# A change to a kernel

A Trainium2 kernel in raw Bass. Each change is traced through the code before it is run; then its result is given, and at the end why.

## The inputs

From the reference program:

~~~python
D_MODEL = 1024
BATCH = 1
SEQ = 512
DEPTH = 1
CHUNK = 64
N_META = 16
BLOCK = 128
N_MIXERS = 3
POOL_WINDOWS = (2, 4, 8, 16)
N_POOL_GROUPS = len(POOL_WINDOWS)
POOL_GROUP = D_MODEL // N_POOL_GROUPS
SWA_HEAD_DIM = 64
SWA_Q_HEADS = D_MODEL // SWA_HEAD_DIM
SWA_KV_HEADS = 2
SWA_WINDOW = 128
SWA_WINDOW_CHUNKS = SWA_WINDOW // CHUNK
DIFF_HEAD_DIM = 64
DIFF_HEADS = D_MODEL // (2 * DIFF_HEAD_DIM)
DIFF_EPS = 1e-5
N_EXPERTS = 32
TOP_K = 4
D_EXPERT = D_MODEL
SWIGLU_ALPHA = 1.702
SWIGLU_LIMIT = 7.0
MOE_BLOCK = 128
DEEPNORM_ALPHA = (2 * DEPTH) ** 0.25
DEEPNORM_BETA = (8 * DEPTH) ** -0.25
LN_EPS = 1e-5
N_POOL_LAYERS = len(range(0, DEPTH, N_MIXERS))
N_SWA_LAYERS = len(range(1, DEPTH, N_MIXERS))
N_DIFF_LAYERS = len(range(2, DEPTH, N_MIXERS))
kernel_name = "hybrid_pool_swa_diff_moe_trunk"
F32 = jnp.float32
~~~

The reference program's inputs, by name, type and shape:

~~~text
x: float32 [1, 512, 1024]
meta_tokens: float32 [16, 1024]
pool_w: float32 [1, 4, 256, 256]
pool_scale: float32 [1, 1024]
swa_wqkv: float32 [0, 1024, 1280]
swa_bqkv: float32 [0, 1280]
swa_wo: float32 [0, 1024, 1024]
swa_bo: float32 [0, 1024]
swa_sinks: float32 [0, 16]
diff_wqkv: float32 [0, 1024, 3072]
diff_wo: float32 [0, 1024, 1024]
diff_lambda: float32 [0, 4, 64]
diff_subln_g: float32 [0, 128]
router_w: float32 [1, 32, 1024]
router_b: float32 [1, 32]
moe_wgu: float32 [1, 32, 1024, 2048]
moe_bgu: float32 [1, 32, 2048]
moe_wd: float32 [1, 32, 1024, 1024]
moe_bd: float32 [1, 32, 1024]
ln_g: float32 [1, 2, 1024]
ln_b: float32 [1, 2, 1024]
~~~

## The kernel

This version passes the check below. Parts that the changes do not touch are left out, as marked.

~~~python
from contextlib import ExitStack
import numpy as np
import concourse.bass as bass
from concourse import mybir
P = 128
SEQ, D, META = 512, 1024, 16
NT = SEQ // P
KD = D // P
WINDOWS = (2, 4, 8, 16)
NG = len(WINDOWS)
GW = D // NG
E, TOPK, F = 32, 4, 1024
BANK = 512
NB = 3
ALPHA = 2.0 ** 0.25
LN_EPS = 1e-5
LIMIT, SWISH = 7.0, 1.702
EP = E + 1
BQ = 2 * F // 4
# ... lines 20 to 53 stand in the diff
            return ctx.enter_context(nc.sbuf_tensor(name, shape, dt))
        def sem(name):
            return ctx.enter_context(nc.semaphore(name))
        h1_dram = nc.dram_tensor("h1_rows", [SEQ, D], F32, kind="Internal").ap()
        acc_dram = nc.dram_tensor("acc_rows", [SEQ + P, D], F32, kind="Internal").ap()
        gub_dram = nc.dram_tensor("gu_bias_parts", [NB, E, 2 * F], BF16, kind="Internal").ap()
        db_dram = nc.dram_tensor("d_bias_parts", [NB, E, D], BF16, kind="Internal").ap()
# ... lines 61 to 74 stand in the diff
        var = sb("var", [P, NT])
# ... lines 76 to 84 stand in the diff
        topf = sb("topf", [P, NT, 8])
# ... lines 86 to 93 stand in the diff
        value = sb("value", [P, NT, EP, 2])
        tri16 = sb("tri16", [P, P], BF16)
        ones16 = sb("ones16", [P, P], BF16)
# ... lines 97 to 124 stand in the diff
        ps_t = ctx.enter_context(nc.psum_tensor("ps_t", [P, 2, BANK], F32))
        x_landed = [sem(f"x_landed{t}") for t in range(NT)]
        consts_landed = sem("consts_landed")
# ... lines 128 to 146 left out
        h1_stored = sem("h1_stored")
        acc_stored = sem("acc_stored")
# ... lines 149 to 153 left out
        bias_stored = sem("bias_stored")
        zeros_set = sem("zeros_set")
        small_cast = sem("small_cast")
# ... lines 157 to 159 left out
        chosen_ready = sem("chosen_ready")
        ranked = sem("ranked")
# ... lines 162 to 170 stand in the diff
        db_used = sem("db_used")
        hot_step = sem("hot_step")
        hot_used = sem("hot_used")
# ... lines 174 to 180 stand in the diff
        y_free = sem("y_free")
# ... lines 182 to 188 stand in the diff
        x_tables = sem("x_tables")
        x_step = sem("x_step")
# ... lines 191 to 196 left out
        x_turned = sem("x_turned")
        x_xt = sem("x_xt")
# ... lines 199 to 204 left out
        x_hturned = sem("x_hturned")
        x_ht = sem("x_ht")
# ... lines 207 to 210 left out
        wide2_landed = sem("wide2_landed")
# ... lines 212 to 223 left out
        def turn(dst, src):
            for k in range(KD):
                last = nc.tensor.transpose(dst[:, k // 4, (k % 4) * P:(k % 4 + 1) * P],
                                           src[:, k * P:(k + 1) * P], ident)
            return last
        def gate_up_bias():
            for n in range(4):
                last = nc.tensor.matmul(ps_gu[:, n, :], three16[:], gu_bias[:, n * BANK:(n + 1) * BANK],
                                        start=True, stop=False)
            return last
        def gate_up(k):
            for n in range(4):
# ... lines 236 to 241 stand in the diff
                                        start=True, stop=False)
            return last
        def down(k):
            for n in range(2):
# ... lines 246 to 251 stand in the diff
            return last
        block = ctx.enter_context(nc.Block())
        @block.sync
        def _(sp):
# ... lines 256 to 261 stand in the diff
                sp.dma_start(gu_ring[:, k, :], wgu_v[e, :, k, :]).then_inc(gu_landed[k], 16)
            def load_wd(e, k2):
                sp.dma_start(wd_ring[:, 2 * k2:2 * k2 + 2, :], wd_v[e, :, 2 * k2:2 * k2 + 2, :])\
                    .then_inc(wd_landed[k2], 16)
            def load_gu_bias(e):
# ... lines 267 to 276 stand in the diff
            load_d_bias(0)
# ... lines 278 to 301 stand in the diff
                sp.wait_ge(x_tables, 1)
                for j in range(MORE):
                    with sp.Fori(0, E) as e:
# ... lines 305 to 321 left out
        def _(act):
# ... lines 323 to 326 left out
            act.dma_start(brow[:, BQ:], bd[0].rearrange("e (q n) -> (e q) n", q=4)).then_inc(biases_landed, 16)
            act.dma_start(wide[:, 1, :], ln_g[0, 0].partition_broadcast(P)).then_inc(wide_landed, 16)
            act.dma_start(wide[:, 2, :], ln_b[0, 0].partition_broadcast(P)).then_inc(wide_landed, 16)
            act.dma_start(rwt[:], router_wt.rearrange("(k p) e -> p k e", p=P)).then_inc(router_landed, 16)
# ... lines 331 to 340 stand in the diff
                    if t >= 2:
                        act.wait_ge(mixed, t - 1)
                    copy_turned(turned[:, t % 2], ps_gu[:, 2 * (t % 2):2 * (t % 2) + 2, :])\
# ... lines 344 to 354 left out
            for t in range(NT):
# ... lines 356 to 360 left out
                copy_turned(turned[:, t % 2], ps_gu[:, 2 * (t % 2):2 * (t % 2) + 2, :]).then_inc(h1_copied, 1)
                nc.scalar.activation(z[:, t, :], h1[:, t, :], ACT.Copy, scale=ALPHA).then_inc(h1_scaled, 1)
# ... lines 363 to 393 stand in the diff
            largest = act.value_load(most[0:1, 0:1], min_val=0, max_val=SEQ)
            with act.If(largest > P):
                act.wait_ge(x_tables, 1)
                with act.Fori(0, NX) as n:
                    need = act.value_load(over_i[0:1, bass.ds(n, 1)], min_val=0, max_val=1)
# ... lines 399 to 409 stand in the diff
                act.wait_ge(last_var, t + 1)
                nc.scalar.activation(std[:, t:t + 1], var[:, t:t + 1], ACT.Sqrt).then_inc(last_std, 1)
        @block.gpsimd
        def _(pool):
            nc.gpsimd.memset(prev[:], 0.0).then_inc(meta_cleared, 1)
            nc.gpsimd.memset(gu_bias[:], 0.0).then_inc(zeros_set, 1)
            nc.gpsimd.memset(d_bias[:], 0.0).then_inc(zeros_set, 1)
            pool.sem_inc(y_free, 1)
# ... lines 418 to 430 stand in the diff
                pool.wait_ge(gained, t + 1)
                nc.gpsimd.tensor_tensor(h1[:, t, :], h1[:, t, :], wide[:, 2, :], ALU.add).then_inc(h1_ready, 1)
            pool.wait_ge(h1_stored, 16 * NT)
            pool.wait_ge(h1_scaled, NT)
            pool.wait_ge(gidx_ready, 3)
            gather().then_inc(xg_landed, 16)
# ... lines 437 to 460 stand in the diff
            with pool.If(largest > P):
                pool.wait_ge(x_tables, 1)
                pool.sem_inc(x_free, 1)
# ... lines 464 to 477 left out
            for t in range(NT):
                pool.wait_ge(last_gained, t + 1)
                nc.gpsimd.tensor_tensor(h1[:, t, :], h1[:, t, :], wide[:, 2, :], ALU.add).then_inc(last_ready, 1)
        @block.vector
        def _(dve):
# ... lines 483 to 491 stand in the diff
            dve.wait_ge(biases_landed, 32)
            nc.vector.tensor_copy(bpart[:, 0, :], brow).then_inc(bias_step, 1)
            dve.wait_ge(bias_step, 1)
            nc.vector.tensor_tensor(bres, brow, bpart[:, 0, :], ALU.subtract).then_inc(bias_step, 1)
# ... lines 496 to 578 left out
            dve.wait_ge(ranked, 1)
            nc.vector.scalar_tensor_tensor(out=place[:, :, 0:E],
                                           in0=ps_y[:, 1, 0:NT * E].rearrange("p (t e) -> p t e", t=NT), scalar=1.0,
                                           in1=chosen[:], op0=ALU.add, op1=ALU.mult).then_inc(place_ready, 1)
# ... lines 583 to 650 stand in the diff
                for j in range(MORE):
                    nc.vector.tensor_scalar(over[:, j * E:(j + 1) * E], count[:], float(P * (j + 1)), None, ALU.is_gt)\
# ... lines 653 to 687 left out
            for t in range(NT + 1):
# ... lines 689 to 698 left out
                if t >= 1:
                    dve.wait_ge(last_std, t)
                    inverse_root(t - 1, last_rstd)
                    nc.vector.tensor_scalar(h1[:, t - 1, :], xin[:, t - 1, :], mv[:, t - 1, 0:1], rstd[:, t - 1:t],
                                            ALU.subtract, ALU.mult).then_inc(last_normed, 1)
                    dve.wait_ge(last_normed, t)
                    nc.vector.tensor_tensor(h1[:, t - 1, :], h1[:, t - 1, :], wide[:, 1, :], ALU.mult)\
# ... lines 706 to 712 stand in the diff
                    pe.wait_ge(meta_landed, 16)
                if t >= 2:
                    pe.wait_ge(pooled_copied, t - 1)
# ... lines 716 to 722 stand in the diff
                last.then_inc(pooled, 1)
            def mix_rows(t):
# ... lines 725 to 728 left out
                dst = (ps_y if t % 2 == 0 else ps_t)[:].rearrange("p b n -> p (b n)")
                for g in range(NG):
                    for k in range(2):
                        last = nc.tensor.matmul(dst[:, g * GW:(g + 1) * GW], turned[:, t % 2, 2 * g + k, :],
# ... lines 733 to 758 left out
            for t in range(NT):
                dst = rank[:, t * E:(t + 1) * E]
# ... lines 761 to 763 left out
            for t in range(NT):
                last = nc.tensor.matmul(ps_t[:, 1, 0:E], ones16[:], chosen16[:, t, :], start=(t == 0),
                                        stop=(t == NT - 1))
            last.then_inc(ranked, 1)
            listed = ps_t[:, 0, 0:2]
            pe.wait_ge(hot_step, 2)
            pe.wait_ge(logits_read, NT)
# ... lines 771 to 829 stand in the diff
                with pe.Fori(0, NX) as n:
                    need = pe.value_load(over_i[0:1, bass.ds(n, 1)], min_val=0, max_val=1)
                    with pe.If(need > 0):
                        q = pe.value_load(seq_i[0:1, bass.ds(n, 1)], min_val=1, max_val=NX)
# ... lines 834 to 840 stand in the diff
                        for k in range(KD):
# ... lines 842 to 860 stand in the diff
    nc = bacc.Bacc("TRN2", target_bir_lowering=False, num_devices=1)
# ... lines 862 to 869 left out
~~~

## The check

Each version is built for the chip and then run in the instruction-level simulator with its race detector on. The run must end, and the outputs must be finite and agree with the reference within bounds. A version can fail by a data race, a semaphore race, a deadlock, NaN or inf, wrong values, a read of memory that it has not written, or a refusal by the build. The simulator fills memory that was never written with NaN and refuses most reads of bytes that still belong to an earlier tile.

## Change 1, to the kernel above

~~~diff
--- before.py
+++ after.py
@@ -20,34 +20,59 @@
 ABSENT = 4096
 MORE = SEQ // P - 1
 NX = MORE * E
-F32, BF16, I32, U32 = mybir.dt.float32, mybir.dt.bfloat16, mybir.dt.int32, mybir.dt.uint32
+F32, F32R, BF16 = mybir.dt.float32, mybir.dt.float32r, mybir.dt.bfloat16
+I32, U32 = mybir.dt.int32, mybir.dt.uint32
 ALU, ACT, AX = mybir.AluOpType, mybir.ActivationFunctionType, mybir.AxisListType
-C_ID, C_BAND = 0, P
-C_SLOT = C_BAND + NG * 2 * P
+GU, DN = 0, 1
+UNITS = [(GU, k) for k in range(KD)] + [(DN, j) for j in range(KD // 2)]
+WHOLE = [(GU, 2), (GU, 5), (DN, 1)]
+SPLIT = [u for u in UNITS if u not in WHOLE]
+RING = 3
+SG, SA = sum(u[0] == GU for u in SPLIT), len(SPLIT)
+WG, WA = len(UNITS[:KD]) - SG, len(WHOLE)
+UW = 2 * F
+assert SA % RING == 0 and (GU, KD - 1) in SPLIT and (DN, KD // 2 - 1) in SPLIT
+def nth(e, unit):
+    like, gates_up, both = (SPLIT, SG, SA) if unit in SPLIT else (WHOLE, WG, WA)
+    i = like.index(unit)
+    if isinstance(e, int) and e == 0:
+        return i
+    if isinstance(e, int) and e == E:
+        return gates_up + both * (E - 1) + i - gates_up
+    return e * both + (gates_up - both + i)
+def ring_slot(e, unit):
+    i = SPLIT.index(unit)
+    if isinstance(e, int) and e in (0, E):
+        return (nth(e, unit)) % RING
+    return (SG + i) % RING
+C_ID = 0
+C_SLOT = C_ID + P
 C_EXP = C_SLOT + P
-C_TRI = C_EXP + E
-C_ONE3 = C_TRI + P
-C_TOK = C_ONE3 + P
+C_TOK = C_EXP + E
 C_SPARE = C_TOK + NT
 C_ALL = C_SPARE + 1
+M_BAND = 0
+M_TRI = M_BAND + NG * 2 * P
+M_ONE3 = M_TRI + P
+M_ALL = M_ONE3 + P
 def shape_constants():
-    c = np.zeros((P, C_ALL), np.float32)
+    c, m = np.zeros((P, C_ALL), np.float32), np.zeros((P, M_ALL), np.float32)
     i = np.arange(P)
+    s, t = i[:, None], i[None, :]
     c[:, C_ID:C_ID + P] = np.eye(P)
-    s, t = i[:, None], i[None, :]
+    c[:, C_SLOT:C_SLOT + P] = i + 1
+    c[:, C_EXP:C_EXP + E] = np.arange(E)
+    c[:, C_TOK:C_TOK + NT] = i[:, None] + P * np.arange(NT) - ABSENT
+    c[:, C_SPARE] = SEQ + i
     for g, win in enumerate(WINDOWS):
         own = ((s <= t) & (s > t - win)) / win - (s == t)
         before = (s - P > t - win) / win
-        at = C_BAND + g * 2 * P
-        c[:, at:at + P], c[:, at + P:at + 2 * P] = own, before
-    c[:, C_SLOT:C_SLOT + P] = i + 1
-    c[:, C_EXP:C_EXP + E] = np.arange(E)
-    c[:, C_TRI:C_TRI + P] = s < t
-    c[:NB, C_ONE3:C_ONE3 + P] = 1
-    c[:, C_TOK:C_TOK + NT] = i[:, None] + P * np.arange(NT) - ABSENT
-    c[:, C_SPARE] = SEQ + i
-    return c
-def trunk(nc, x, meta, consts, pool_w, pool_scale, router_wt, router_b, wgu, bgu, wd, bd, ln_g, ln_b, out):
+        at = M_BAND + g * 2 * P
+        m[:, at:at + P], m[:, at + P:at + 2 * P] = own, before
+    m[:, M_TRI:M_TRI + P] = s < t
+    m[:NB, M_ONE3:M_ONE3 + P] = 1
+    return c, m
+def trunk(nc, x, meta, consts, masks, pool_w, pool_scale, router_wt, router_b, wgu, bgu, wd, bd, ln_g, ln_b, out):
     ctx = ExitStack()
     with ctx:
         def sb(name, shape, dt=F32):
@@ -61,14 +86,6 @@
         cst = sb("cst", [P, C_ALL])
         gu_ring = sb("gu_ring", [P, KD, 2 * F])
         wd_ring = sb("wd_ring", [P, KD, D])
-        xin = sb("xin", [P, NT, D])
-        prev = sb("prev", [P, D])
-        turned = sb("turned", [P, 2, KD, P])
-        pw = sb("pw", [P, NG * 2, GW])
-        z = sb("z", [P, NT, D])
-        h1 = sb("h1", [P, NT, D])
-        wide = sb("wide", [P, 3, D])
-        rwt = sb("rwt", [P, KD, E])
         rb = sb("rb", [P, E])
         stats = sb("stats", [P, NT, 2, 6])
         mv = sb("mv", [P, NT, 2])
@@ -76,9 +93,6 @@
         std = sb("std", [P, NT])
         rstd = sb("rstd", [P, NT])
         fix = sb("fix", [P, NT])
-        brow = z[:, 2, 0:BQ + D // 4]
-        bres = z[:, 3, 0:BQ + D // 4]
-        bpart = sb("bpart", [P, NB, BQ + D // 4], BF16)
         logit = sb("logit", [P, NT, E])
         top = sb("top", [P, NT, 8])
         topi = sb("topi", [P, NT, 8], U32)
@@ -86,8 +100,6 @@
         gexp = sb("gexp", [P, NT, TOPK])
         gsum = sb("gsum", [P, NT])
         gates = sb("gates", [P, NT, TOPK])
-        pick = xin[:, 0, 0:NT * TOPK * E].rearrange("p (t k e) -> p t k e", t=NT, k=TOPK)
-        pickg = xin[:, 1, 0:NT * TOPK * E].rearrange("p (t k e) -> p t k e", t=NT, k=TOPK)
         chosen = sb("chosen", [P, NT, E])
         chosen16 = sb("chosen16", [P, NT, E], BF16)
         place = sb("place", [P, NT, EP])
@@ -97,28 +109,51 @@
         three16 = sb("three16", [P, P], BF16)
         count = sb("count", [1, E])
         most = sb("most", [1, 1], I32)
-        hot = xin[:, 3, 0:NT * P].rearrange("p (t s) -> p t s", t=NT)
+        hot = sb("hot", [P, NT, P])
         val = sb("val", [P, NT, 2])
         slot = sb("slot", [P, EP, 2])
         gidx = sb("gidx", [P, 1], I32)
         sidx_all = sb("sidx_all", [P, EP], I32)
         sidx = sb("sidx", [P, 1], I32)
-        xg = h1[:, 0, :]
-        xt = h1[:, 2, :].rearrange("p (k n) -> p k n", n=P)
-        gate = z[:, 0, :]
-        sig = z[:, 1, :]
-        up = z[:, 2, :]
-        hid = z[:, 3, :]
-        ht = h1[:, 3, :].rearrange("p (k n) -> p k n", n=P)
-        y = h1[:, 1, :]
         gu_bias = sb("gu_bias", [P, 2 * F], BF16)
         d_bias = sb("d_bias", [P, D], BF16)
-        place_x = xin[:, 2, 0:NT * NX].rearrange("p (t n) -> p t n", t=NT)
+        place_x = sb("place_x", [P, NT, NX])
         over = sb("over", [1, NX])
         seq_f = sb("seq_f", [1, NX])
         over_i = sb("over_i", [1, NX], I32)
         seq_i = sb("seq_i", [1, NX], I32)
         slot_x = sb("slot_x", [P, 2])
+        with ExitStack() as early:
+            def sb_early(name, shape, dt=F32):
+                return early.enter_context(nc.sbuf_tensor(name, shape, dt))
+            xin = sb_early("xin", [P, NT, D])
+            wide = sb_early("wide", [P, 3, D])
+            prev = sb_early("prev", [P, D])
+            pw = sb_early("pw", [P, NG * 2, GW])
+            msk = sb_early("msk", [P, M_ALL])
+            turned = sb_early("turned", [P, 2, KD, P])
+            bpart = sb_early("bpart", [P, NB, BQ + D // 4], BF16)
+            rwt = sb_early("rwt", [P, KD, E])
+            z = sb_early("z", [P, NT, D])
+            h1 = sb_early("h1", [P, NT, D])
+        brow, bres = z[:, 2, 0:BQ + D // 4], z[:, 3, 0:BQ + D // 4]
+        pick = turned[:, 0].rearrange("p k n -> p (k n)")[:, 0:NT * TOPK * E]\
+            .rearrange("p (t k e) -> p t k e", t=NT, k=TOPK)
+        pickg = turned[:, 0].rearrange("p k n -> p (k n)")[:, NT * TOPK * E:]\
+            .rearrange("p (t k e) -> p t k e", t=NT, k=TOPK)
+        high = sb("high", [P, RING, UW], F32R)
+        low = sb("low", [P, RING, UW], F32R)
+        xt_high = sb("xt_high", [P, KD, P], F32R)
+        xt_low = sb("xt_low", [P, KD, P], F32R)
+        ht_high = sb("ht_high", [P, KD, P], F32R)
+        ht_low = sb("ht_low", [P, KD, P], F32R)
+        xt = sb("xt", [P, KD, P])
+        ht = sb("ht", [P, KD, P])
+        gate = sb("gate", [P, F])
+        sig = sb("sig", [P, F])
+        up = sb("up", [P, F])
+        xg = sb("xg", [P, D])
+        y = sb("y", [P, D])
         ident = cst[:, C_ID:C_ID + P]
         ps_gu = ctx.enter_context(nc.psum_tensor("ps_gu", [P, 4, BANK], F32))
         ps_y = ctx.enter_context(nc.psum_tensor("ps_y", [P, 2, BANK], F32))
@@ -162,9 +197,11 @@
         place_ready = sem("place_ready")
         most_ready = sem("most_ready")
         gu_landed = [sem(f"gu_landed{k}") for k in range(KD)]
-        gu_used = sem("gu_used")
         wd_landed = [sem(f"wd_landed{k}") for k in range(KD // 2)]
-        wd_used = sem("wd_used")
+        high_ready = sem("high_ready")
+        low_ready = sem("low_ready")
+        split_used = sem("split_used")
+        whole_used = sem("whole_used")
         gub_landed = sem("gub_landed")
         gub_used = sem("gub_used")
         db_landed = sem("db_landed")
@@ -174,7 +211,9 @@
         gidx_ready = sem("gidx_ready")
         xg_landed = sem("xg_landed")
         xg_turned = sem("xg_turned")
-        xt_ready = sem("xt_ready")
+        xt_high_ready = sem("xt_high_ready")
+        xt_low_ready = sem("xt_low_ready")
+        xt_whole_ready = sem("xt_whole_ready")
         act_step = sem("act_step")
         gate_ready = sem("gate_ready")
         up_ready = sem("up_ready")
@@ -182,7 +221,9 @@
         sig_ready = sem("sig_ready")
         hid_ready = sem("hid_ready")
         hid_turned = sem("hid_turned")
-        ht_ready = sem("ht_ready")
+        ht_high_ready = sem("ht_high_ready")
+        ht_low_ready = sem("ht_low_ready")
+        ht_whole_ready = sem("ht_whole_ready")
         y_ready = sem("y_ready")
         sidx_ready = sem("sidx_ready")
         rows_added = sem("rows_added")
@@ -236,6 +277,15 @@
                 last = nc.tensor.matmul(ps_gu[:, n, :], xt[:, k, :], gu_ring[:, k, n * BANK:(n + 1) * BANK],
                                         start=False, stop=(k == KD - 1))
             return last
+        def gate_up_parts(k, s):
+            for n in range(4):
+                cols = slice(n * BANK, (n + 1) * BANK)
+                nc.tensor.matmul(ps_gu[:, n, :], xt_high[:, k, :], high[:, s, cols], start=False, stop=False)
+                nc.tensor.matmul(ps_gu[:, n, :], xt_high[:, k, :], low[:, s, cols], start=False, stop=False)
+            for n in range(4):
+                last = nc.tensor.matmul(ps_gu[:, n, :], xt_low[:, k, :], high[:, s, n * BANK:(n + 1) * BANK],
+                                        start=False, stop=(k == KD - 1))
+            return last
         def down_bias():
             for n in range(2):
                 last = nc.tensor.matmul(ps_y[:, n, :], three16[:], d_bias[:, n * BANK:(n + 1) * BANK],
@@ -246,6 +296,22 @@
                 last = nc.tensor.matmul(ps_y[:, n, :], ht[:, k, :], wd_ring[:, k, n * BANK:(n + 1) * BANK],
                                         start=False, stop=(k == KD - 1))
             return last
+        def down_parts(j, s):
+            for k in (2 * j, 2 * j + 1):
+                for n in range(2):
+                    at = (k % 2) * D + n * BANK
+                    nc.tensor.matmul(ps_y[:, n, :], ht_high[:, k, :], high[:, s, at:at + BANK],
+                                     start=False, stop=False)
+                    nc.tensor.matmul(ps_y[:, n, :], ht_high[:, k, :], low[:, s, at:at + BANK],
+                                     start=False, stop=False)
+                for n in range(2):
+                    at = (k % 2) * D + n * BANK
+                    last = nc.tensor.matmul(ps_y[:, n, :], ht_low[:, k, :], high[:, s, at:at + BANK],
+                                            start=False, stop=(k == KD - 1))
+            return last
+        def raw(unit):
+            kind, i = unit
+            return gu_ring[:, i, :] if kind == GU else wd_ring[:, 2 * i:2 * i + 2, :].rearrange("p k n -> p (k n)")
         def list_slots(bank):
             for t in range(NT):
                 last = nc.tensor.matmul(bank, hot[:, t, :], val[:, t, :], start=(t == 0), stop=(t == NT - 1))
@@ -256,6 +322,7 @@
             for t in range(NT):
                 sp.dma_start(xin[:, t, :], x[0, t * P:(t + 1) * P, :]).then_inc(x_landed[t], 16)
                 if t == 0:
+                    sp.dma_start(msk[:], masks).then_inc(consts_landed, 16)
                     sp.dma_start(cst[:], consts).then_inc(consts_landed, 16)
             sp.dma_start(pw[:], pool_w[0].rearrange("g (k p) n -> p (g k) n", p=P)).then_inc(pw_landed, 16)
             def load_gu(e, k):
@@ -267,10 +334,15 @@
                 sp.dma_start(gu_bias[0:NB, :], gub_dram[:, e, :]).then_inc(gub_landed, 16)
             def load_d_bias(e):
                 sp.dma_start(d_bias[0:NB, :], db_dram[:, e, :]).then_inc(db_landed, 16)
+            def reuse(e, unit):
+                if unit in SPLIT:
+                    sp.wait_ge(low_ready, nth(e, unit) + 1)
+                else:
+                    sp.wait_ge(whole_used, nth(e, unit) + 1)
             for k in range(KD):
                 load_gu(0, k)
-            for k2 in range(KD // 2):
-                load_wd(0, k2)
+            for j in range(KD // 2):
+                load_wd(0, j)
             sp.wait_ge(bias_stored, 32 * NB)
             sp.wait_ge(zeros_set, 2)
             load_gu_bias(0)
@@ -278,24 +350,30 @@
             sp.wait_ge(gub_used, 1)
             load_gu_bias(1)
             for k in range(KD):
-                sp.wait_ge(gu_used, k + 1)
+                reuse(0, (GU, k))
                 load_gu(1, k)
-            with sp.Fori(2, E) as e:
-                sp.wait_ge(db_used, e - 1)
-                load_d_bias(e - 1)
-                for k2 in range(KD // 2):
-                    sp.wait_ge(wd_used, (e - 2) * (KD // 2) + (k2 + 1))
-                    load_wd(e - 1, k2)
+            def ahead(e):
                 sp.wait_ge(gub_used, e)
                 load_gu_bias(e)
                 for k in range(KD):
-                    sp.wait_ge(gu_used, (e - 1) * KD + (k + 1))
+                    reuse(e - 1, (GU, k))
                     load_gu(e, k)
+                sp.wait_ge(db_used, e - 1)
+                load_d_bias(e - 1)
+                for j in range(KD // 2):
+                    reuse(e - 1, (DN, j))
+                    load_wd(e - 1, j)
+            ahead(2)
+            with sp.Fori(3, E) as e:
+                ahead(e)
             sp.wait_ge(db_used, E - 1)
             load_d_bias(E - 1)
-            for k2 in range(KD // 2):
-                sp.wait_ge(wd_used, (E - 2) * (KD // 2) + k2 + 1)
-                load_wd(E - 1, k2)
+            for j in range(KD // 2):
+                reuse(E - 1, (DN, j))
+                load_wd(E - 1, j)
+            sp.wait_ge(split_used, nth(E, (DN, KD // 2 - 1)) + 1)
+            sp.dma_start(wide[:, 1, :], ln_g[0, 1].partition_broadcast(P)).then_inc(wide2_landed, 16)
+            sp.dma_start(wide[:, 2, :], ln_b[0, 1].partition_broadcast(P)).then_inc(wide2_landed, 16)
             sp.wait_ge(most_ready, 1)
             largest = sp.value_load(most[0:1, 0:1], min_val=0, max_val=SEQ)
             with sp.If(largest > P):
@@ -331,10 +409,25 @@
             act.dma_start(rb[:], router_b[0].partition_broadcast(P)).then_inc(router_landed, 16)
             def copy_turned(dst, src):
                 return nc.scalar.activation(dst.rearrange("p (b k) n -> p b (k n)", b=2), src, ACT.Copy)
+            def copy_whole(dst, kind):
+                ks = [i for w, i in WHOLE if w == kind] if kind == GU else \
+                    [k for w, i in WHOLE if w == kind for k in (2 * i, 2 * i + 1)]
+                for k in ks:
+                    last = nc.scalar.activation(dst[:, k, :], ps_t[:, k // 4, (k % 4) * P:(k % 4 + 1) * P], ACT.Copy)
+                return last
+            def high_part(e, unit):
+                n = nth(e, unit)
+                if not (isinstance(n, int) and n < RING):
+                    act.wait_ge(split_used, n + 1 - RING)
+                if unit[0] == GU:
+                    act.wait_ge(gu_landed[unit[1]], e * 16 + 16)
+                else:
+                    act.wait_ge(wd_landed[unit[1]], e * 16)
+                nc.scalar.activation(high[:, ring_slot(e, unit), :], raw(unit), ACT.Copy).then_inc(high_ready, 1)
             def sigmoid():
-                return nc.scalar.activation(sig, gate, ACT.Sigmoid, scale=SWISH)
+                return nc.scalar.activation(sig[:], gate[:], ACT.Sigmoid, scale=SWISH)
             def weigh(g):
-                return nc.scalar.activation(y.rearrange("p (b n) -> p b n", b=2), ps_y[:], ACT.Copy, scale=g)
+                return nc.scalar.activation(y[:].rearrange("p (b n) -> p b n", b=2), ps_y[:], ACT.Copy, scale=g)
             for t in range(NT + 2):
                 if t < NT:
                     act.wait_ge(pooled, t + 1)
@@ -363,31 +456,49 @@
                 act.wait_ge(h1_scaled, t + 1)
                 act.dma_start(acc_dram[t * P:(t + 1) * P, :], z[:, t, :]).then_inc(acc_stored, 16)
             act.dma_start(acc_dram[SEQ:SEQ + P, :], z[:, 0, :]).then_inc(acc_stored, 16)
-            act.dma_start(wide[:, 1, :], ln_g[0, 1].partition_broadcast(P)).then_inc(wide2_landed, 16)
-            act.dma_start(wide[:, 2, :], ln_b[0, 1].partition_broadcast(P)).then_inc(wide2_landed, 16)
             act.wait_ge(exp_in, 1)
             nc.scalar.activation(gexp[:], gexp[:], ACT.Exp).then_inc(exp_done, 1)
+            def iteration(e):
+                first, second = isinstance(e, int) and e == 0, isinstance(e, int) and e == 1
+                for unit in UNITS:
+                    if unit in SPLIT and not (first and unit[0] == DN):
+                        high_part(e, unit)
+                    if unit == (GU, 2) and not (first or second):
+                        act.wait_ge(split_used, nth(e - 1, (DN, KD // 2 - 1)) + 1)
+                        act.wait_ge(y_free, e - 1)
+                        weigh(slot[:, e - 2:e - 1, 1] if isinstance(e, int) else slot[:, bass.ds(e - 2, 1), 1])\
+                            .then_inc(y_ready, 1)
+                    if unit == (GU, KD - 1) and not first:
+                        act.wait_ge(hid_turned, e)
+                        copy_turned(ht_high[:], ps_t[:]).then_inc(ht_high_ready, 1)
+                        copy_whole(ht, DN).then_inc(ht_whole_ready, 1)
+                    if unit == (DN, 2):
+                        act.wait_ge(xg_turned, e + 2)
+                        copy_turned(xt_high[:], ps_t[:]).then_inc(xt_high_ready, 1)
+                        copy_whole(xt, GU).then_inc(xt_whole_ready, 1)
+                act.wait_ge(gate_ready, e + 1)
+                sigmoid().then_inc(sig_ready, 1)
             act.wait_ge(h1_stored, 16 * NT)
             act.wait_ge(acc_stored, 16 * (NT + 1))
+            act.wait_ge(bias_stored, 32 * NB)
+            act.wait_ge(ranked, 1)
             act.wait_ge(xg_turned, 1)
-            copy_turned(xt, ps_t[:]).then_inc(xt_ready, 1)
-            act.wait_ge(xg_turned, 2)
-            copy_turned(xt, ps_t[:]).then_inc(xt_ready, 1)
-            act.wait_ge(gate_ready, 1)
-            sigmoid().then_inc(sig_ready, 1)
-            act.wait_ge(hid_turned, 1)
-            copy_turned(ht, ps_t[:]).then_inc(ht_ready, 1)
-            with act.Fori(1, E) as e:
-                act.wait_ge(xg_turned, e + 2)
-                copy_turned(xt, ps_t[:]).then_inc(xt_ready, 1)
-                act.wait_ge(gate_ready, e + 1)
-                sigmoid().then_inc(sig_ready, 1)
-                act.wait_ge(wd_used, e * (KD // 2))
-                act.wait_ge(y_free, e)
-                weigh(slot[:, bass.ds(e - 1, 1), 1]).then_inc(y_ready, 1)
-                act.wait_ge(hid_turned, e + 1)
-                copy_turned(ht, ps_t[:]).then_inc(ht_ready, 1)
-            act.wait_ge(wd_used, E * (KD // 2))
+            copy_turned(xt_high[:], ps_t[:]).then_inc(xt_high_ready, 1)
+            copy_whole(xt, GU).then_inc(xt_whole_ready, 1)
+            iteration(0)
+            iteration(1)
+            with act.Fori(2, E) as e:
+                iteration(e)
+            act.wait_ge(split_used, nth(E - 1, (DN, KD // 2 - 1)) + 1)
+            act.wait_ge(y_free, E - 1)
+            weigh(slot[:, E - 2, 1:2]).then_inc(y_ready, 1)
+            act.wait_ge(hid_turned, E)
+            copy_turned(ht_high[:], ps_t[:]).then_inc(ht_high_ready, 1)
+            copy_whole(ht, DN).then_inc(ht_whole_ready, 1)
+            for unit in UNITS[KD:]:
+                if unit in SPLIT:
+                    high_part(E, unit)
+            act.wait_ge(split_used, nth(E, (DN, KD // 2 - 1)) + 1)
             act.wait_ge(y_free, E)
             weigh(slot[:, E - 1, 1:2]).then_inc(y_ready, 1)
             act.wait_ge(most_ready, 1)
@@ -399,11 +510,11 @@
                     with act.If(need > 0):
                         q = act.value_load(seq_i[0:1, bass.ds(n, 1)], min_val=1, max_val=NX)
                         act.wait_ge(x_turned, q)
-                        copy_turned(xt, ps_t[:]).then_inc(x_xt, 1)
+                        copy_turned(xt[:], ps_t[:]).then_inc(x_xt, 1)
                         act.wait_ge(x_gate, q)
                         sigmoid().then_inc(x_sig, 1)
                         act.wait_ge(x_hturned, q)
-                        copy_turned(ht, ps_t[:]).then_inc(x_ht, 1)
+                        copy_turned(ht[:], ps_t[:]).then_inc(x_ht, 1)
                         act.wait_ge(x_d, q)
                         weigh(slot_x[:, 1:2]).then_inc(x_y, 1)
             for t in range(NT):
@@ -418,13 +529,13 @@
             last_row, last_sum = pool.to_reg(SEQ - 1), pool.to_reg(SEQ + P - 1)
             def gather():
                 return nc.gpsimd.indirect_dma_start(
-                    out=xg, out_offset=None, in_=h1_dram,
+                    out=xg[:], out_offset=None, in_=h1_dram,
                     in_offset=bass.IndirectOffsetOnAxis(ap=gidx[:, 0:1], axis=0),
                     bounds_check=last_row, oob_is_err=False)
             def scatter():
                 return nc.gpsimd.indirect_dma_start(
                     out=acc_dram, out_offset=bass.IndirectOffsetOnAxis(ap=sidx[:, 0:1], axis=0),
-                    in_=y, in_offset=None,
+                    in_=y[:], in_offset=None,
                     bounds_check=last_sum, oob_is_err=True, compute_op=ALU.add)
             pool.wait_ge(wide_landed, 48)
             for t in range(NT):
@@ -437,24 +548,30 @@
             pool.wait_ge(gidx_ready, 6)
             pool.wait_ge(xg_turned, 1)
             gather().then_inc(xg_landed, 16)
-            with pool.Fori(1, E) as e:
-                listed_e1, turned_e, added_e = pool.to_reg(e * 3 + 6), pool.to_reg(e + 1), pool.to_reg(e * 16)
+            pool.wait_ge(gidx_ready, 9)
+            pool.wait_ge(xg_turned, 2)
+            gather().then_inc(xg_landed, 16)
+            with pool.Fori(2, E) as e:
+                listed_e1, turned_e, before = pool.to_reg(e * 3 + 6), pool.to_reg(e + 1), pool.to_reg(e - 1)
+                added = pool.to_reg((e - 1) * 16)
                 pool.wait_ge(h1_stored, 16 * NT)
                 pool.wait_ge(gidx_ready, listed_e1)
                 pool.wait_ge(xg_turned, turned_e)
                 gather().then_inc(xg_landed, 16)
-                nc.gpsimd.tensor_copy(sidx[:], sidx_all[:, bass.ds(e - 1, 1)]).then_inc(sidx_ready, 1)
+                nc.gpsimd.tensor_copy(sidx[:], sidx_all[:, bass.ds(e - 2, 1)]).then_inc(sidx_ready, 1)
                 pool.wait_ge(acc_stored, 16 * (NT + 1))
-                pool.wait_ge(sidx_ready, e)
-                pool.wait_ge(y_ready, e)
+                pool.wait_ge(sidx_ready, before)
+                pool.wait_ge(y_ready, before)
                 scatter().then_inc(rows_added, 16)
-                pool.wait_ge(rows_added, added_e)
+                pool.wait_ge(rows_added, added)
                 pool.sem_inc(y_free, 1)
-            nc.gpsimd.tensor_copy(sidx[:], sidx_all[:, E - 1:E]).then_inc(sidx_ready, 1)
-            pool.wait_ge(sidx_ready, E)
-            pool.wait_ge(y_ready, E)
-            scatter().then_inc(rows_added, 16)
-            pool.wait_ge(rows_added, E * 16)
+            for e in (E - 2, E - 1):
+                nc.gpsimd.tensor_copy(sidx[:], sidx_all[:, e:e + 1]).then_inc(sidx_ready, 1)
+                pool.wait_ge(sidx_ready, e + 1)
+                pool.wait_ge(y_ready, e + 1)
+                scatter().then_inc(rows_added, 16)
+                pool.wait_ge(rows_added, (e + 1) * 16)
+                pool.sem_inc(y_free, 1)
             pool.wait_ge(xg_landed, (E + 1) * 16)
             pool.wait_ge(most_ready, 1)
             largest = pool.value_load(most[0:1, 0:1], min_val=0, max_val=SEQ)
@@ -483,9 +600,9 @@
             nc.vector.memset(ones16[:], 1.0).then_inc(small_cast, 1)
             nc.vector.memset(place[:], 0.0).then_inc(small_cast, 1)
             nc.vector.memset(value[:], 0.0).then_inc(small_cast, 1)
-            dve.wait_ge(consts_landed, 16)
-            nc.vector.tensor_copy(tri16[:], cst[:, C_TRI:C_TRI + P]).then_inc(small_cast, 1)
-            nc.vector.tensor_copy(three16[:], cst[:, C_ONE3:C_ONE3 + P]).then_inc(small_cast, 1)
+            dve.wait_ge(consts_landed, 32)
+            nc.vector.tensor_copy(tri16[:], msk[:, M_TRI:M_TRI + P]).then_inc(small_cast, 1)
+            nc.vector.tensor_copy(three16[:], msk[:, M_ONE3:M_ONE3 + P]).then_inc(small_cast, 1)
             dve.wait_ge(small_cast, 5)
             nc.vector.tensor_copy(value[:, :, 0:E, 0],
                                   cst[:, C_TOK:C_TOK + NT].unsqueeze(2).to_broadcast([P, NT, E])).then_inc(small_cast, 1)
@@ -583,68 +700,92 @@
             dve.wait_ge(place_ready, 2)
             def one_hot(at):
                 return nc.vector.tensor_tensor(
-                    hot, at.to_broadcast([P, NT, P]),
+                    hot[:], at.to_broadcast([P, NT, P]),
                     cst[:, C_SLOT:C_SLOT + P].unsqueeze(1).to_broadcast([P, NT, P]), ALU.is_equal)
             listed = ps_t[:, 0, 0:2]
-            one_hot(place[:, :, 0:1]).then_inc(hot_step, 1)
-            nc.vector.tensor_copy(val[:], value[:, :, 0, :]).then_inc(hot_step, 1)
-            dve.wait_ge(hot_used, 1)
-            nc.vector.tensor_copy(slot[:, 0, :], listed).then_inc(gidx_ready, 1)
-            nc.vector.tensor_scalar(sidx_all[:, 0:1], listed[:, 0:1], float(ABSENT), cst[:, C_SPARE:C_SPARE + 1],
-                                    ALU.add, ALU.min).then_inc(gidx_ready, 1)
-            nc.vector.tensor_scalar(gidx[:], listed[:, 0:1], float(ABSENT), None, ALU.add).then_inc(gidx_ready, 1)
+            def list_part(e):
+                if isinstance(e, int):
+                    at, what = place[:, :, e:e + 1], value[:, :, e, :]
+                else:
+                    at = place[:, :, bass.ds(e, 1)]
+                    what = value[:, :, bass.ds(e, 1), :].rearrange("p t o c -> p t (o c)")
+                one_hot(at).then_inc(hot_step, 1)
+                nc.vector.tensor_copy(val[:], what).then_inc(hot_step, 1)
+            def read_list(e):
+                if isinstance(e, int):
+                    slot_e, sidx_e = slot[:, e, :], sidx_all[:, e:e + 1]
+                else:
+                    slot_e = slot[:, bass.ds(e, 1), :].rearrange("p o c -> p (o c)")
+                    sidx_e = sidx_all[:, bass.ds(e, 1)]
+                dve.wait_ge(hot_used, e + 1)
+                if not (isinstance(e, int) and e == 0):
+                    dve.wait_ge(xg_landed, e * 16)
+                nc.vector.tensor_copy(slot_e, listed).then_inc(gidx_ready, 1)
+                nc.vector.tensor_scalar(sidx_e, listed[:, 0:1], float(ABSENT), cst[:, C_SPARE:C_SPARE + 1],
+                                        ALU.add, ALU.min).then_inc(gidx_ready, 1)
+                nc.vector.tensor_scalar(gidx[:], listed[:, 0:1], float(ABSENT), None, ALU.add).then_inc(gidx_ready, 1)
+            list_part(0)
+            read_list(0)
             nc.vector.tensor_copy(count[:], ps_t[0:1, 1, 0:E]).then_inc(route_step, 1)
             dve.wait_ge(route_step, rs + 6 + 2 * NT)
             nc.vector.tensor_reduce(most[:], count[:], AX.X, ALU.max).then_inc(most_ready, 1)
             def clamp_gate():
-                return nc.vector.tensor_scalar(gate, ps_gu[:, 0:2, :].rearrange("p b n -> p (b n)"), LIMIT, None,
+                return nc.vector.tensor_scalar(gate[:], ps_gu[:, 0:2, :].rearrange("p b n -> p (b n)"), LIMIT, None,
                                                ALU.min)
             def clamp_up():
-                return nc.vector.tensor_scalar(up, ps_gu[:, 2:4, :].rearrange("p b n -> p (b n)"), LIMIT, -LIMIT,
+                return nc.vector.tensor_scalar(up[:], ps_gu[:, 2:4, :].rearrange("p b n -> p (b n)"), LIMIT, -LIMIT,
                                                ALU.min, ALU.max)
             def up_gate():
-                return nc.vector.scalar_tensor_tensor(out=up, in0=up, scalar=1.0, in1=gate,
+                return nc.vector.scalar_tensor_tensor(out=up[:], in0=up[:], scalar=1.0, in1=gate[:],
                                                       op0=ALU.add, op1=ALU.mult)
             def hidden():
-                return nc.vector.tensor_tensor(hid, up, sig, ALU.mult)
-            one_hot(place[:, :, 1:2]).then_inc(hot_step, 1)
-            nc.vector.tensor_copy(val[:], value[:, :, 1, :]).then_inc(hot_step, 1)
-            dve.wait_ge(hot_used, 2)
-            dve.wait_ge(xg_landed, 16)
-            nc.vector.tensor_copy(slot[:, 1, :], listed).then_inc(gidx_ready, 1)
-            nc.vector.tensor_scalar(sidx_all[:, 1:2], listed[:, 0:1], float(ABSENT), cst[:, C_SPARE:C_SPARE + 1],
-                                    ALU.add, ALU.min).then_inc(gidx_ready, 1)
-            nc.vector.tensor_scalar(gidx[:], listed[:, 0:1], float(ABSENT), None, ALU.add).then_inc(gidx_ready, 1)
-            dve.wait_ge(acc_stored, 16 * (NT + 1))
-            dve.wait_ge(gu_used, KD)
-            clamp_gate().then_inc(gate_ready, 1)
-            clamp_up().then_inc(up_ready, 1)
-            dve.wait_ge(gate_ready, 1)
-            dve.wait_ge(up_ready, 1)
-            up_gate().then_inc(act_step, 1)
-            dve.wait_ge(act_step, 1)
-            dve.wait_ge(sig_ready, 1)
-            hidden().then_inc(hid_ready, 1)
-            with dve.Fori(1, E) as e:
-                one_hot(place[:, :, bass.ds(e + 1, 1)]).then_inc(hot_step, 1)
-                nc.vector.tensor_copy(val[:], value[:, :, bass.ds(e + 1, 1), :].rearrange("p t o c -> p t (o c)"))\
-                    .then_inc(hot_step, 1)
-                dve.wait_ge(hot_used, e + 2)
-                dve.wait_ge(xg_landed, e * 16 + 16)
-                nc.vector.tensor_copy(slot[:, bass.ds(e + 1, 1), :].rearrange("p o c -> p (o c)"), listed)\
-                    .then_inc(gidx_ready, 1)
-                nc.vector.tensor_scalar(sidx_all[:, bass.ds(e + 1, 1)], listed[:, 0:1], float(ABSENT),
-                                        cst[:, C_SPARE:C_SPARE + 1], ALU.add, ALU.min).then_inc(gidx_ready, 1)
-                nc.vector.tensor_scalar(gidx[:], listed[:, 0:1], float(ABSENT), None, ALU.add).then_inc(gidx_ready, 1)
-                dve.wait_ge(gu_used, e * KD + KD)
-                clamp_gate().then_inc(gate_ready, 1)
-                clamp_up().then_inc(up_ready, 1)
+                return nc.vector.tensor_tensor(up[:], up[:], sig[:], ALU.mult)
+            def low_part(e, unit):
+                dve.wait_ge(high_ready, nth(e, unit) + 1)
+                s = ring_slot(e, unit)
+                nc.vector.tensor_tensor(low[:, s, :], raw(unit), high[:, s, :].bitcast(F32), ALU.subtract)\
+                    .then_inc(low_ready, 1)
+            def low_turned(dst, top_part):
+                return nc.vector.tensor_tensor(dst[:].rearrange("p k n -> p (k n)"),
+                                               ps_t[:].rearrange("p b n -> p (b n)"),
+                                               top_part[:].rearrange("p k n -> p (k n)").bitcast(F32), ALU.subtract)
+            def iteration(e):
+                first = isinstance(e, int) and e == 0
+                for unit in UNITS:
+                    if unit in SPLIT and not (first and unit[0] == DN):
+                        low_part(e, unit)
+                    if unit == (GU, 0):
+                        list_part(e + 1)
+                    if unit == (GU, 3):
+                        read_list(e + 1)
+                    if unit == (GU, KD - 1) and not first:
+                        dve.wait_ge(ht_high_ready, e)
+                        low_turned(ht_low, ht_high).then_inc(ht_low_ready, 1)
+                    if unit == (DN, 2):
+                        dve.wait_ge(xt_high_ready, e + 2)
+                        low_turned(xt_low, xt_high).then_inc(xt_low_ready, 1)
+                        dve.wait_ge(split_used, nth(e, (GU, KD - 1)) + 1)
+                        clamp_gate().then_inc(gate_ready, 1)
+                        clamp_up().then_inc(up_ready, 1)
                 dve.wait_ge(gate_ready, e + 1)
                 dve.wait_ge(up_ready, e + 1)
                 up_gate().then_inc(act_step, 1)
                 dve.wait_ge(act_step, e + 1)
                 dve.wait_ge(sig_ready, e + 1)
                 hidden().then_inc(hid_ready, 1)
+            dve.wait_ge(acc_stored, 16 * (NT + 1))
+            dve.wait_ge(h1_stored, 16 * NT)
+            dve.wait_ge(xt_high_ready, 1)
+            low_turned(xt_low, xt_high).then_inc(xt_low_ready, 1)
+            iteration(0)
+            iteration(1)
+            with dve.Fori(2, E) as e:
+                iteration(e)
+            dve.wait_ge(ht_high_ready, E)
+            low_turned(ht_low, ht_high).then_inc(ht_low_ready, 1)
+            for unit in UNITS[KD:]:
+                if unit in SPLIT:
+                    low_part(E, unit)
             dve.wait_ge(most_ready, 1)
             largest = dve.value_load(most[0:1, 0:1], min_val=0, max_val=SEQ)
             with dve.If(largest > P):
@@ -706,7 +847,7 @@
                         .then_inc(last_gained, 1)
         @block.tensor
         def _(pe):
-            pe.wait_ge(consts_landed, 16)
+            pe.wait_ge(consts_landed, 32)
             def pool_rows(t):
                 pe.wait_ge(x_landed[t], 16)
                 if t == 0:
@@ -716,7 +857,7 @@
                 before = prev[:, :] if t == 0 else xin[:, t - 1, :]
                 for c in range(KD):
                     dst = ps_gu[:, 2 * (t % 2) + c // 4, (c % 4) * P:(c % 4 + 1) * P]
-                    band = cst[:, C_BAND + (c // 2) * 2 * P:C_BAND + (c // 2 + 1) * 2 * P]
+                    band = msk[:, M_BAND + (c // 2) * 2 * P:M_BAND + (c // 2 + 1) * 2 * P]
                     cols = slice(c * P, (c + 1) * P)
                     nc.tensor.matmul(dst, xin[:, t, cols], band[:, 0:P], start=True, stop=False)
                     last = nc.tensor.matmul(dst, before[:, cols], band[:, P:2 * P], start=False, stop=True)
@@ -771,59 +912,67 @@
             list_slots(listed).then_inc(hot_used, 1)
             pe.wait_ge(xg_landed, 16)
             pe.wait_ge(most_ready, 1)
-            turn(ps_t, xg).then_inc(xg_turned, 1)
-            pe.wait_ge(gub_landed, 16)
-            gate_up_bias().then_inc(gub_used, 1)
-            pe.wait_ge(xt_ready, 1)
-            for k in range(KD):
-                pe.wait_ge(gu_landed[k], 16)
-                last = gate_up(k)
-                last.then_inc(gu_used, 1)
-                if k == 1:
-                    pe.wait_ge(hot_step, 4)
-                    list_slots(listed).then_inc(hot_used, 1)
-            pe.wait_ge(xg_landed, 32)
-            turn(ps_t, xg).then_inc(xg_turned, 1)
-            pe.wait_ge(hid_ready, 1)
-            pe.wait_ge(xt_ready, 2)
-            turn(ps_t, hid).then_inc(hid_turned, 1)
-            with pe.Fori(1, E) as e:
+            turn(ps_t, xg[:]).then_inc(xg_turned, 1)
+            def gate_up_unit(e, k):
+                if (GU, k) in SPLIT:
+                    pe.wait_ge(low_ready, nth(e, (GU, k)) + 1)
+                    gate_up_parts(k, ring_slot(e, (GU, k))).then_inc(split_used, 1)
+                else:
+                    pe.wait_ge(gu_landed[k], e * 16 + 16)
+                    gate_up(k).then_inc(whole_used, 1)
+            def down_unit(e, j):
+                if (DN, j) in SPLIT:
+                    pe.wait_ge(low_ready, nth(e, (DN, j)) + 1)
+                    down_parts(j, ring_slot(e, (DN, j))).then_inc(split_used, 1)
+                else:
+                    pe.wait_ge(wd_landed[j], e * 16)
+                    down(2 * j)
+                    down(2 * j + 1).then_inc(whole_used, 1)
+            def iteration(e):
+                first = isinstance(e, int) and e == 0
                 pe.wait_ge(gub_landed, e * 16 + 16)
-                pe.wait_ge(up_ready, e)
-                pe.wait_ge(gate_ready, e)
+                if not first:
+                    pe.wait_ge(up_ready, e)
+                    pe.wait_ge(gate_ready, e)
                 gate_up_bias().then_inc(gub_used, 1)
-                pe.wait_ge(xt_ready, e + 1)
+                pe.wait_ge(xt_low_ready, e + 1)
+                pe.wait_ge(xt_whole_ready, e + 1)
                 for k in range(KD):
-                    pe.wait_ge(gu_landed[k], e * 16 + 16)
-                    gate_up(k).then_inc(gu_used, 1)
+                    gate_up_unit(e, k)
                     if k == 1:
                         pe.wait_ge(hot_step, e * 2 + 4)
-                        pe.wait_ge(ht_ready, e)
                         list_slots(listed).then_inc(hot_used, 1)
+                    if k == 4 and not first:
+                        pe.wait_ge(hid_ready, e)
+                        pe.wait_ge(gidx_ready, e * 3 + 6)
+                        turn(ps_t, up[:]).then_inc(hid_turned, 1)
+                if not first:
+                    pe.wait_ge(ht_low_ready, e)
+                    pe.wait_ge(ht_whole_ready, e)
                 pe.wait_ge(xg_landed, e * 16 + 32)
-                turn(ps_t, xg).then_inc(xg_turned, 1)
-                pe.wait_ge(db_landed, e * 16)
-                pe.wait_ge(ht_ready, e)
-                down_bias().then_inc(db_used, 1)
-                for k in range(KD):
-                    if k % 2 == 0:
-                        pe.wait_ge(wd_landed[k // 2], e * 16)
-                    last = down(k)
-                    if k % 2 == 1:
-                        last.then_inc(wd_used, 1)
-                pe.wait_ge(hid_ready, e + 1)
-                pe.wait_ge(xt_ready, e + 2)
-                turn(ps_t, hid).then_inc(hid_turned, 1)
+                turn(ps_t, xg[:]).then_inc(xg_turned, 1)
+                if not first:
+                    pe.wait_ge(db_landed, e * 16)
+                    if not (isinstance(e, int) and e == 1):
+                        pe.wait_ge(y_ready, e - 1)
+                    down_bias().then_inc(db_used, 1)
+                    for j in range(KD // 2):
+                        down_unit(e, j)
+            iteration(0)
+            iteration(1)
+            with pe.Fori(2, E) as e:
+                iteration(e)
+            pe.wait_ge(hid_ready, E)
+            pe.wait_ge(xt_low_ready, E + 1)
+            pe.wait_ge(xt_whole_ready, E + 1)
+            turn(ps_t, up[:]).then_inc(hid_turned, 1)
             pe.wait_ge(db_landed, E * 16)
             pe.wait_ge(y_ready, E - 1)
-            pe.wait_ge(ht_ready, E)
             down_bias()
-            for k in range(KD):
-                if k % 2 == 0:
-                    pe.wait_ge(wd_landed[k // 2], E * 16)
-                last = down(k)
-                if k % 2 == 1:
-                    last.then_inc(wd_used, 1)
+            pe.wait_ge(ht_low_ready, E)
+            pe.wait_ge(ht_whole_ready, E)
+            for j in range(KD // 2):
+                down_unit(E, j)
             largest = pe.value_load(most[0:1, 0:1], min_val=0, max_val=SEQ)
             with pe.If(largest > P):
                 pe.wait_ge(x_tables, 1)
@@ -834,7 +983,7 @@
                         pe.wait_ge(x_hot, q * 2)
                         list_slots(listed).then_inc(x_listed, 1)
                         pe.wait_ge(x_rows, q * 16)
-                        turn(ps_t, xg).then_inc(x_turned, 1)
+                        turn(ps_t, xg[:]).then_inc(x_turned, 1)
                         pe.wait_ge(x_weights, q * (16 * (KD + 3)))
                         pe.wait_ge(x_xt, q)
                         gate_up_bias()
@@ -842,19 +991,19 @@
                             last = gate_up(k)
                         last.then_inc(x_gu, 1)
                         pe.wait_ge(x_hid, q)
-                        turn(ps_t, hid).then_inc(x_hturned, 1)
+                        turn(ps_t, up).then_inc(x_hturned, 1)
                         pe.wait_ge(x_ht, q)
                         down_bias()
                         for k in range(KD):
                             last = down(k)
                         last.then_inc(x_d, 1)
-_INS = ["x", "meta_tokens", "consts", "pool_w", "pool_scale", "router_wt", "router_b", "moe_wgu", "moe_bgu",
+_INS = ["x", "meta_tokens", "consts", "masks", "pool_w", "pool_scale", "router_wt", "router_b", "moe_wgu", "moe_bgu",
         "moe_wd", "moe_bd", "ln_g", "ln_b"]
 def kernel(**inputs):
     import concourse.bacc as bacc
     from concourse.bass_utils import run_bass_kernel_spmd
     given = {n: np.ascontiguousarray(a) for n, a in inputs.items()}
-    given["consts"] = shape_constants()
+    given["consts"], given["masks"] = shape_constants()
     given["router_wt"] = np.ascontiguousarray(given["router_w"][0].T)
     given["moe_wgu"] = given["moe_wgu"][0]
     given["moe_wd"] = given["moe_wd"][0]
~~~

### Trace

1. Hunks in order.
   - Constants: `SPLIT`/`WHOLE`, `nth`, `ring_slot`; the masks move to a second tensor, `msk`.
   - SBUF: `xin`, `wide`, `prev`, `pw`, `msk`, `turned`, `bpart`, `rwt`, `z`, `h1` become a released `early` stack. `high`, `low`, `xt_*`, `ht_*`, `gate`, `sig`, `up`, `xg`, `y` follow it. `pick`/`pickg` move to `turned[:, 0]`; `hot` and `place_x` get their own space.
   - Semaphores: `gu_used`, `wd_used`, `xt_ready`, `ht_ready` go; ten new ones come.
   - PE: `gate_up_parts`, `down_parts`; down of expert e-1 runs in iteration e.
   - SP: `reuse`, `ahead`, later `wide` loads. ACT: `high_part`, a shared `iteration`. Pool: scatter trails by two. DVE: `low_part`, `low_turned`. PE: new `iteration`. Host: `masks`.

2. Space. The rings take 65536+32768 = 98304. The early group is 92672 and the late group is 94208 (24576·2, 4096·6, 12288, 8192). The remaining visible tensors come to about 17588: `cst` 1172, `hot` 2048, biases 6144, `place_x` 1536, four `[1, NX]` rows 1536, `value` 1056, `place` 528, and small ones. The total is about 210100 against about 212,800. It fits by roughly 2.7 KB, which small padding does not consume.

3. Numbering. `SPLIT` is GU 0,1,3,4,6,7 and DN 0,2,3, so SG=6, SA=9; WG=2, WA=3. `nth(1,(GU,0))` = 9-3 = 6, right after iteration 0's six. `nth(1,(DN,0))` = 12. `nth(31,(DN,3))`+1 = 279-3+8+1 = 285. `nth(32,(DN,0))` = 6+279+6-6 = 285, the next index. Slots: 9e-3+i ≡ i mod 3, equal to `(SG + i) % RING`. Whole units: iteration 1 starts at 2, the tail DN 1 is 95+2-2 = 95, and 2+93 = 95 came before. The counts hold.

4. Do the late buffers trample live early data? With stack reuse, `high` covers 0-24576 (`xin`, part of `wide`), `low` reaches 49152 (`wide`, `prev`, `pw`, `msk`, start of `turned`), `xt_high` to 53248 and `xt_low` to 57344 (`turned`, `bpart`), `ht_*` to 65536, `xt` to 69632, `ht` to 73728, `gate` to 77824, `sig` to 81920, `up` to 86016, `xg` to 90112, `y` to 94208. ACT first waits `h1_stored`, `acc_stored` 16·5, `bias_stored` 32·NB, `ranked` and `xg_turned` 1. PE reaches that turn only past `most_ready`, after DVE's routing and its use of `pick`. DVE waits `xt_high_ready` 1 before `low_turned`, inheriting those orders. `gather` into `xg` follows `h1_stored` and `gidx_ready` 3, by which time the router has read `h1`.

5. Gathered rows that are out of bounds are left alone. Can PE then read NaN from `xg`? `xg` 86016-90112 lies wholly within `h1` (76288-92672), already written with finite rows. Unused slots carry zero weight. `y`, which passes the end of `h1`, is fully written by `weigh` before the scatter.

6. Ring order. `high_part` unit n waits `split_used` n-2, so slot n-3 is released by PE; its DVE reader came before that. `low_part` waits `high_ready` n+1 and inherits PE's release. SP reloads a split unit after `low_ready` (ACT and DVE have both read) and a whole unit after `whole_used`. Each landing semaphore has one load in flight.

7. `ps_t`, iteration e. PE waits `xt_low_ready` and `xt_whole_ready` e+1, then writes `listed` at k=1. `turn(ps_t, up[:])` at k=4 waits `gidx_ready` 3e+6, the reads of list e+1. The `xg` turn waits `ht_low_ready`, `ht_whole_ready` e and the gather. In iteration 0, `xg_landed` 32 implies `gidx_ready` 6. Every PE write is fenced.

8. Reads of `ps_t`: ACT signals `xt_high_ready`, then runs `copy_whole` on both banks; DVE starts `low_turned` on that signal. Nothing orders these two reads. The Trainium skill's PSUM page says that same-bank, same-quadrant ACT and DVE reads at once raise a collision on silicon. That is a real hardware hazard, recurring for `ht`. No write is involved, however, so an overlap detector that seeks conflicting accesses has no value hazard to find. Whether this detector counts read with read as a bank conflict is not shown; the risk remains open.

9. `ps_gu` and `ps_y`: clamps wait `split_used` for GU 7, and the next bias waits `gate_ready`/`up_ready` e. `weigh` for expert e-2 waits the (DN,3) count of iteration e-1, and PE's `down_bias` waits `y_ready` e-1. At e=1 no weigh is needed. At the tail `y_ready` is 31.

10. Deadlock? Iteration 2: ACT does GU 0 and 1, then waits `split_used` 15 and `y_free` 1, given by the opening `sem_inc`. Pool's e=2 trip needs `gidx_ready` 12 (DVE at GU 3) and `xg_turned` 3, the latter from iteration 1. DVE's GU 3 part needs ACT past `weigh`, which does not need Pool's e=2. Trip 3 waits `y_free` 2, from the scatter of expert 0. PE at k=4 needs `hid_ready` 2, from the end of iteration 1. ACT and DVE at GU 7 then get `hid_turned`; DN 2 gets `xg_turned` e+2 after PE's GU 7. The order is acyclic.

11. Ends: gathers 1+1+1+30 = 33, matching `(E + 1) * 16`. `hid_turned` and `ht_high_ready` reach 32; `xt_low_ready` reaches 33. Final `y_free` waits are 31 and 32: the loop gives 1+30 = 31 and scatter E-2 gives 32. `list_part(32)` indexes column 32 of `EP` = 33, and its zero lists make indices of ABSENT, which the gather skips.

12. In-place `up`: `hidden` waits `act_step`. PE's turn of `up` precedes GU 7, whose count `clamp_up` awaits. `gate` is rewritten only after `sig_ready` of the previous trip.

13. Operands: both sides of each split matmul are `F32R`, the outputs are fp32 PSUM, and each group starts with the bias at `start=True`. `low_turned` takes only one PSUM tensor. high·high + high·low + low·high drops only low·low, so values stay close. `turn(ps_t, up)` without `[:]` is sliced inside `turn`, which is legal on a handle.

14. `wide` rows reload at 20480-28672, over `high` slot 2 and `low` slot 0, after `split_used` 288. The final `xin` loads are in left-out lines; outside the `largest > P` path, `rows_added` 512 would carry all needed orders. `consts_landed` is waited at 32 by PE and DVE.

15. Weighing. No certain fault emerged. The riskiest new access is the pair of `ps_t` reads in step 8: its writes are closed by `pe.wait_ge(xt_whole_ready, e + 1)` and `pe.wait_ge(ht_whole_ready, e)`, while the read pair has no fence. Next is the reused early memory, closed by ACT's `bias_stored`, `acc_stored` and `ranked` waits. The forecast is a pass, with a bank-conflict report as the main alternative.

Verdict before the run: it passes the check (chance of passing: 72 in 100).

### Result

The version failed with a data race.

~~~text
PsumBankConflict: PSUM bank conflict (core 0): DVE READ(ps_t) and the earlier Activation READ(ps_t) both use PSUM bank 6, partitions 0-31, and nothing orders them: the earlier instruction is Activation instruction #42 and engine DVE is only synchronized with Activation instructions through #41.
Prior Instruction I-632 : ACT Activation out=[dt.float32@xt_set+256:[[1024, 128], [1, 128]]] in=[dt.float32@ps_t_set+256:[[1024, 128], [1, 128]], 0, 1, 0] func=ActivationFunctionType.Copy 
Current Instruction I-1196 : DVE TensorTensor wait:S[xt_high_ready]>=1 out=[dt.float32r@xt_low_set:[[1024, 128], [1, 1024]]] in=[dt.float32@ps_t_set:[[1024, 128], [1, 1024]], dt.float32@xt_high_set:[[1024, 128], [1, 1024]]] op=AluOpType.subtract  update:S[xt_low_ready]++1
~~~

## Trying a fix

Step 8 found this pair. Prior I-632, Activation #42, is `copy_whole` reading `ps_t` at 256 (k=2) into `xt`; I-1196 is the first `low_turned`. Its `xt_high_ready` 1 reaches only #41, `copy_turned`. All four `low_turned` calls need the whole-copy count too.

~~~diff
--- before.py
+++ after.py
@@ -761,7 +761,9 @@
                     if unit == (GU, KD - 1) and not first:
                         dve.wait_ge(ht_high_ready, e)
+                        dve.wait_ge(ht_whole_ready, e)
                         low_turned(ht_low, ht_high).then_inc(ht_low_ready, 1)
                     if unit == (DN, 2):
                         dve.wait_ge(xt_high_ready, e + 2)
+                        dve.wait_ge(xt_whole_ready, e + 2)
                         low_turned(xt_low, xt_high).then_inc(xt_low_ready, 1)
                         dve.wait_ge(split_used, nth(e, (GU, KD - 1)) + 1)
@@ -777,4 +779,5 @@
             dve.wait_ge(h1_stored, 16 * NT)
             dve.wait_ge(xt_high_ready, 1)
+            dve.wait_ge(xt_whole_ready, 1)
             low_turned(xt_low, xt_high).then_inc(xt_low_ready, 1)
             iteration(0)
@@ -783,4 +786,5 @@
                 iteration(e)
             dve.wait_ge(ht_high_ready, E)
+            dve.wait_ge(ht_whole_ready, E)
             low_turned(ht_low, ht_high).then_inc(ht_low_ready, 1)
             for unit in UNITS[KD:]:
~~~

Each `low_turned` now follows the last `copy_whole` of the same turn, so no two `ps_t` reads overlap. ACT issues that copy straight after the high copy and waits for nothing from DVE between them, so no cycle arises. The counts match: `xt` 1 and e + 2, `ht` e and E. No space is added. The remaining risk is a second fault in the reused early memory, the ring or the left-out closing lines, which the first fault hid. Chance of passing: 77 in 100.

The patched version passed the check.

The run confirms that the reported pair is ordered and that the rest of the program passes in the simulator; the patched version was not run on a chip. The patch cures the fault. It gives up the overlap of `low_turned` with `copy_whole` and leaves the high-part waits beside it implied by the new ones. No run tested the four added waits apart. The printed code shows no further place to mend.

## Why change 1 failed

The deciding rule is that reads by two engines in one PSUM bank and quadrant need an order. The Trainium skill's PSUM page states it, reads against reads included, and the check applies it.

Before the change, only ACT read the turned rows in `ps_t`. DVE read the slot list there, and PE's turns and waits stood between the two readers. The change gave each turn of the main expert passes two readers; in the printed overflow path under `largest > P`, `low_turned` is not called.

A chip would be exposed too. The same page measured ScalarE read with VectorE read in overlapping streams as `PSUM_COLLISION`, mostly with wrong data. This kernel on a chip: not run.

The trace in hindsight. Step 8 found the exact pair and recalled the rule, then discounted it: "No write is involved, however, so an overlap detector that seeks conflicting accesses has no value hazard to find." It left open whether the check counts read with read, and the forecast leaned on a detector that does not. The page it had just cited makes such a pair a bank conflict, and the result shows the check reporting it under the class of data race. The missing order did not depend on timing: in ACT's program order `copy_whole` follows the instruction whose increment DVE waited for.

Step 8's "both banks" is right for `xt` (k = 2 and 5), of which it speaks. For `ht` the clash is in one bank only, since k = 2 and 3 both have `k // 4` equal to 0.

Step 15 says "No certain fault emerged", although the missing order in step 8 was certain. Step 7 checks only PE's writes, so its result could not close a clash between two readers. The patched version passed, so the check found no second fault behind this one.

To carry over. When a change makes ScalarE and VectorE both read one PSUM tensor, check that their reads in each bank and quadrant that they share are ordered, in either direction, directly or through another engine. The order must cover the last read there of the engine that goes first, not only an earlier one. Two reads by different engines in one bank and quadrant count as a conflict when nothing orders them.
